# Two transformer layers: convolution, retention, forgetting and sparse attention, MLPs, normalisation

A Trainium2 kernel in Tile, and a series of changes to it. Each change is traced through the code, then its result is given.

Weights arrive group by group: `wdma` loads a raw tile, and `wsplit` forms a `hi` part on the Scalar engine and a `lo` remainder on the Vector engine, one group ahead of the matmuls that use it. `unit` issues the matmuls of one output block into PSUM and, after them, the evacuation that the previous unit left in `self.pend`; `later` holds a further deferred step in `self.wait`. In `l2_mix` the units are interleaved with ticks of `Attention`, which compute scores, a softmax, transposes and the product with `v` over successive ticks, ending in `hilo` writes to `self.y`. `l2_down` with `c == 3` adds the last MLP output to `self.x2n`, collects sums of squares in `self.ssf`, and `scaled` normalises and stores each row block of 128. Semaphores between engines are derived from the recorded accesses to each tile, and a tile takes a slot of its tag at its first write.

## The inputs

The reference program's inputs, by name, type and shape:

~~~text
x: float32 [1, 512, 1024]
norm1_g: float32 [1024]
w_in: float32 [1024, 3584]
conv_w: float32 [3, 512]
conv_norm_g: float32 [512]
ret_norm_g: float32 [512]
w_out: float32 [1024, 1024]
norm2_g: float32 [1024]
w_up: float32 [1024, 4096]
w_down: float32 [4096, 1024]
final_norm_g: float32 [1024]
c_2: float32 [1, 1024]
w_ada_2: float32 [1024, 6144]
b_ada_2: float32 [6144]
g_norm1_2: float32 [1024]
w_in_2: float32 [1024, 5452]
b_forget_2: float32 [8]
rel_bias_2: float32 [32, 8]
w_branch_fox_2: float32 [512, 1024]
w_branch_dsa_2: float32 [512, 1024]
w_out_2: float32 [1024, 1024]
g_norm2_2: float32 [1024]
w_mlp1_2: float32 [1024, 4096]
w_mlp2_2: float32 [4096, 1024]
g_final_2: float32 [1024]
~~~

## The kernel

This version passes the check below. Parts that the changes do not touch are left out, as marked.

~~~python
import numpy as np
import concourse.bass as bass
from concourse import mybir
F32 = mybir.dt.float32
F32R = mybir.dt.float32r
AF = mybir.ActivationFunctionType
OP = mybir.AluOpType
AX = mybir.AxisListType
S = 512
D = 1024
NT = S // 128
KT = D // 128
EPS = 1e-6
NEG = -1.0e30
LOWEST = -3.0e38
N_OUT = (1, S, D)
LAG = 3
WARM = 10
RATE = (0.55, 0.8)
VECS = [("norm1_g", 8), ("conv_w", 12), ("conv_norm_g", 4), ("norm2_g", 8), ("final_norm_g", 8),
        ("g_norm1_2", 8), ("g_norm2_2", 8), ("b_ada_2", 48)]
VOFF, _o = {}, 0
for _n, _c in VECS:
    VOFF[_n] = _o
    _o += _c
NV = _o
def weight_groups():
    g = []
    def full(key, w, c0, n, r0=0):
        for j in range(n):
            g.append(((key, j), w, r0, 8, c0 + 256 * j, 256))
    full("rq", "w_in", 1536, 2)
    full("rk", "w_in", 2048, 2)
    full("rv", "w_in", 2560, 2)
    full("rg", "w_in", 3072, 2)
    for half in range(2):
        for key, c0 in (("cc", 512), ("ch", 1024), ("cb", 0)):
            g.append(((key, half), "w_in", 0, 8, c0 + 256 * half, 256))
    full("wo", "w_out", 0, 4)
    for up, down in (((0, 1), 0), ((2,), 1), ((3,), 2), ((), 3)):
        for c in up:
            full("up%d" % c, "w_up", 1024 * c, 4)
        full("dn%d" % down, "w_down", 0, 4, 1024 * down)
    full("qi", "w_in_2", 3080, 1)
    for j in range(2):
        g.append((("qf", j), "w_in_2", 0, 8, 256 * j, 256))
# ... lines 47 to 65 left out
GROUPS = weight_groups()
GIDX = {k[0]: j for j, k in enumerate(GROUPS)}
# ... lines 68 to 114 left out
def dap(ap, off, dims):
    return bass.AP(tensor=ap.tensor, offset=ap.offset + off, ap=dims)
class Kern:
    def __init__(self, nc, tc, I, out, dbg=None):
        self.nc, self.tc, self.I, self.out, self.dbg = nc, tc, I, out, dbg
        self.gdma, self.gsplit = {}, {}
        self.y, self.qkv, self.gates = {}, {}, {}
        self.pend = self.wait = None
        self.banks = []
    def S8(self, shape, dt=F32, name="s8t"):
        return self.s8.tile(shape, dt, tag="s8", name=name)
    def act(self, nk, dt, name):
        aps = []
        for t0 in range(0, nk, 4):
            t = self.S8([128, min(4, nk - t0), S], dt, name)
            aps += [t[:, j, :] for j in range(min(4, nk - t0))]
        return aps
    def W5(self, name, dt=F32, n=S):
        return self.wk.tile([128, n], dt, tag="w5", name=name)
    def X4(self, name, n=D):
        return self.wk.tile([128, n], F32, tag="x4", bufs=3, name=name)
    def P(self, tag, name):
        return self.ps.tile([128, S], F32, tag=tag, bufs={"M": 3, "A": 2, "B": 2, "C": 1}[tag], name=name)
    def small(self, n, name):
        return self.sm.tile([128, n], F32, tag="sm", name=name)
    def dump(self, name, aps):
        if self.dbg is None or name not in self.dbg:
            return
        for j, ap in enumerate(aps):
            self.nc.gpsimd.dma_start(self.dbg[name][j], ap if ap.dtype == F32 else ap.bitcast(F32))
    def col(self, name, j=0, n=1):
        o = VOFF[name] + j
        return self.V[:, o:o + n]
    def wdma(self, j):
        if j >= len(GROUPS) or j in self.gdma:
            return
        nk, ncol = GROUPS[j][3], GROUPS[j][5]
        if GROUPS[j][0] == ("qi", 0):
            raw = self.S8([128, nk, ncol], F32, "raw")
        else:
            raw = self.wp.tile([128, nk, ncol], F32, tag="raw", bufs=2, name="raw")
        self.nc.sync.dma_start(raw, self.I["wts"][j].rearrange("p (k c) -> p k c", k=nk))
        self.gdma[j] = raw
    def wsplit(self, j, part, parts=2, by_k=False):
        if j >= len(GROUPS):
            return
        nc = self.nc
        self.wdma(j)
        raw = self.gdma[j]
        nk, ncol = GROUPS[j][3], GROUPS[j][5]
        if j not in self.gsplit:
            if GROUPS[j][0] in (("rq", 0), ("qi", 0), ("m0", 0), ("m0", 1)):
                hi, lo = (self.S8([128, nk, ncol], F32R, "wqi") for _ in range(2))
            else:
                hi = self.wp.tile([128, nk, ncol], F32R, tag="whi", bufs=2, name="whi")
                lo = self.wp.tile([128, nk, ncol], F32R, tag="wlo", bufs=2, name="wlo")
            self.gsplit[j] = (hi, lo, set())
        hi, lo, done = self.gsplit[j]
        if (part, parts) in done:
            return
        done.add((part, parts))
        if by_k:
            ks = slice(part * nk // parts, (part + 1) * nk // parts)
            a, b, c = raw[:, ks, :], hi[:, ks, :], lo[:, ks, :]
        else:
            cs = slice(part * ncol // parts, (part + 1) * ncol // parts) if part >= 0 else slice(0, ncol)
            a, b, c = raw[:, :, cs], hi[:, :, cs], lo[:, :, cs]
        if part < 0:
            g = self.gB[:, 0, GROUPS[j][4] + cs.start:GROUPS[j][4] + cs.stop]
            nc.vector.tensor_tensor(a, a, g.unsqueeze(1).to_broadcast([128, nk, cs.stop - cs.start]), op=OP.mult)
            return
        nc.scalar.activation(b, a, AF.Copy)
        nc.vector.tensor_tensor(c, a, b.bitcast(F32), op=OP.subtract)
    def group(self, key):
        j = GIDX[key]
        for p in range(2):
            if j not in self.gsplit or len(self.gsplit[j][2]) < 2:
                self.wsplit(j, p)
        self.wdma(j + 1)
        return self.gsplit[j][0], self.gsplit[j][1]
    def mm3(self, ps, lh, ll, rh, rl, start, stop):
        mm = self.nc.tensor.matmul
        mm(ps, lh, rh, start=start, stop=False)
        mm(ps, lh, rl, start=False, stop=False)
        mm(ps, ll, rh, start=False, stop=stop)
    def tiles_T(self, cols, xh, xl, ts=slice(0, S), ks=None, part=(True, True), pss=None):
        nk = cols[0][0].shape[1]
        ks = list(range(nk)) if ks is None else ks
        n = ts.stop - ts.start
        if pss is None:
            pss = [self.P(self.banks.pop(0) if self.banks else "M" if j < 3 else "C", "mmps")[:, :n]
                   for j in range(len(cols))]
        for k in ks:
            for ps, (hi, lo, m) in zip(pss, cols):
                cs = slice(m * 128, (m + 1) * 128)
                self.mm3(ps, hi[:, k, cs], lo[:, k, cs], xh[k][:, ts], xl[k][:, ts],
                         part[0] and k == ks[0], part[1] and k == ks[-1])
        return pss
    def tile_N(self, ps, hi, lo, i, xh, xl, k0=0, nk=8, start=True, stop=True):
        mm = self.nc.tensor.matmul
        ts = slice(i * 128, (i + 1) * 128)
        for k in range(nk):
            mm(ps, xh[k0 + k][:, ts], hi[:, k, :], start=start and k == 0, stop=False)
            mm(ps, xl[k0 + k][:, ts], hi[:, k, :], start=False, stop=False)
            mm(ps, xh[k0 + k][:, ts], lo[:, k, :], start=False, stop=stop and k == nk - 1)
    def units_T(self, key, xh, xl, evac, m0=0):
        j = GIDX[key]
        nm = GROUPS[j][5] // 128
        def make(m):
            def mm():
                hi, lo = self.group(key)
                ps, = self.tiles_T([(hi, lo, m)], xh, xl)
                return lambda: evac(m0 + m, ps)
            return mm, [(j + 1, p) for p in range(2) if m == p * (nm // 2)], nm == 4
        return [make(m) for m in range(nm)]
    def units_N(self, key, xh, xl, evac):
        j = GIDX[key]
        def make(b):
            def mm():
                hi, lo = self.group(key)
                ps = self.P("M", "mmps")
                for t in range(2):
                    self.tile_N(ps[:, 256 * t:256 * t + 256], hi, lo, 2 * b + t, xh, xl)
                return lambda: evac(b, ps)
            return mm, [(j + 1, b)], False
        return [make(b) for b in range(2)]
    def later(self, f=None):
        w, self.wait = self.wait, f
        if w:
            w()
    def flush(self):
        if self.pend:
            self.pend()
            self.pend = None
    def unit(self, u, front=None, fill=None, chain=None):
        if front:
            front()
        ev = u[0]()
        if chain:
            chain.chain_a()
        for j, p in u[1]:
            if p or chain:
                self.wsplit(j, p)
        if chain:
            chain.chain_b()
        self.flush()
        for j, p in u[1]:
            self.wsplit(j, p)
        if fill:
            fill()
        self.pend = ev
    def rstd(self, dst, ss, n, width, bias=EPS):
        ms = self.small(width, "ms")
        if isinstance(bias, float):
            self.nc.vector.tensor_scalar(ms, ss, 1.0 / n, bias, op0=OP.mult, op1=OP.add)
        else:
            self.nc.vector.scalar_tensor_tensor(ms, ss, 1.0 / n, bias, op0=OP.mult, op1=OP.add)
        self.nc.gpsimd.tensor_tensor(dst, ms, self.mhalf[:, :width], op=OP.pow)
    def colsum(self, ps1, sq, i):
        self.nc.tensor.matmul(ps1, sq[:, i * 128:(i + 1) * 128], self.ones[:, 0:1], start=True, stop=True)
    def hilo(self, hi, lo, src, scale=None):
        nc = self.nc
        if scale is None:
            nc.scalar.activation(hi, src, AF.Copy)
            nc.vector.tensor_tensor(lo, src, hi.bitcast(F32), op=OP.subtract)
        else:
            nc.scalar.mul(hi, src, scale)
            nc.vector.scalar_tensor_tensor(lo, src, scale, hi.bitcast(F32), op0=OP.mult, op1=OP.subtract)
    def bcast_cols(self, cols, tag, name):
        ps = self.P(tag, name)
        for i in range(cols.shape[1]):
            self.nc.tensor.transpose(ps[:, i * 128:(i + 1) * 128], cols[:, i:i + 1].to_broadcast([128, 128]),
                                     self.ident)
        return ps[:, :128 * cols.shape[1]]
# ... lines 289 to 300 left out
    def start(self):
        nc, I, cp = self.nc, self.I, self.cp
        self.ones = cp.tile([128, 128], F32, name="ones")
        nc.vector.memset(self.ones, 1.0)
        self.mhalf = cp.tile([128, 16], F32, name="mhalf")
# ... lines 306 to 312 left out
        C = cp.tile([128, NV + 258], F32, name="C")
# ... lines 314 to 319 left out
        for g in range(2):
            raw.append(self.wp.tile([128, 8, 256], F32, tag="raw", bufs=2, name="raw"))
# ... lines 322 to 334 left out
        def square(k):
            if k == 0:
                nc.scalar.activation(ssq, self.h[k], AF.Square)
            else:
                sq = self.W5("sq1")
                nc.scalar.activation(sq, self.h[k], AF.Square)
                self.later(lambda: nc.vector.tensor_tensor(ssq, sq, ssq, op=OP.add))
# ... lines 342 to 361 left out
    def stats1(self, ssq):
        nc, cp = self.nc, self.cp
        self.rs, self.rsh = cp.tile([128, 4], F32, name="rs1"), cp.tile([128, 4], F32, name="rsh1")
# ... lines 365 to 387 left out
        def late_loads():
            nc.gpsimd.dma_start(self.dec, self.I["k_dec"].rearrange("p (h s) -> p h s", h=4))
            rg["b"] = self.W5("rgb")
            nc.gpsimd.dma_start(rg["b"], dap(self.I["ret_norm_g"], 0, [[0, 128], [1, S]]))
        def ev_rope(dst):
            def ev(m, ps):
                t1, t2 = self.W5("rp1"), self.W5("rp2")
                nc.scalar.copy(t2[0:64], ps[64:128])
                nc.scalar.copy(t2[64:128], ps[0:64])
                nc.vector.tensor_tensor(t1, ps, cosT, op=OP.mult)
                nc.vector.tensor_tensor(t2, t2, sinT, op=OP.mult)
                nc.vector.tensor_tensor(dst[m], t1, t2, op=OP.add)
            return ev
        def ev_v(g):
            def ev(b, ps):
                for t in range(2):
                    i = 2 * b + t
                    nc.scalar.mul(self.rv[:, i, g * 256:(g + 1) * 256], ps[:, 256 * t:256 * t + 256],
                                  self.rs[:, i:i + 1])
            return ev
        def ev_g(g):
            def ev(b, ps):
                cs = slice(g * 256, (g + 1) * 256)
                for t in range(2):
                    i = 2 * b + t
                    p = ps[:, 256 * t:256 * t + 256]
                    w = self.W5("th", n=256)
                    nc.scalar.activation(w, p, AF.Tanh, scale=self.rsh[:, i:i + 1])
                    nc.vector.scalar_tensor_tensor(w, w, 1.0, p, op0=OP.add, op1=OP.mult)
                    nc.vector.scalar_tensor_tensor(self.G[:, i, cs], w, self.rsh[:, i:i + 1], rg["b"][:, cs],
                                                   op0=OP.mult, op1=OP.mult)
            return ev
        def ev_cc(j, ps):
            t = self.W5("cp", n=S + 2)
            nc.vector.memset(t[:, 0:2], 0.0)
            nc.vector.tensor_tensor(t[:, 2:], ps, self.rBB, op=OP.mult)
            prod[j] = t
# ... lines 425 to 434 left out
        def ev_cb(j, ps):
            y = cv[j]
            nc.vector.tensor_tensor(y, ps, y, op=OP.mult)
            csq[j] = self.W5("csq")
            nc.scalar.activation(csq[j], y, AF.Square)
# ... lines 440 to 507 left out
        def plan(g, *slots):
            for n in slots:
                side.setdefault(n, []).append(lambda: next(g))
# ... lines 511 to 533 left out
    def ada_start(self):
        self.cB = self.X4("cB")
        self.nc.gpsimd.dma_start(self.cB, dap(self.I["c_2"], 0, [[0, 128], [1, D]]))
        self.adac = self.cp.tile([128, 48], F32, name="adacc")
        self.adaj = 0
        self.adaw = {}
    def ada_load(self, j):
        if j < 48:
            self.adaw[j] = self.X4("adaw")
            self.nc.gpsimd.dma_start(self.adaw[j], self.I["w_ada_t"][j])
# ... lines 544 to 556 left out
    def ada_end(self):
        nc = self.nc
        self.ada = self.cp.tile([128, 48], F32, name="ada")
        nc.vector.tensor_tensor(self.ada, self.adac, self.col("b_ada_2", 0, 48), op=OP.add)
        self.cg1 = self.cp.tile([128, 8], F32, name="cg1")
# ... lines 562 to 564 left out
        self.cg2 = self.cp.tile([128, 8], F32, name="cg2")
        nc.vector.scalar_tensor_tensor(self.cg2, self.ada[:, 32:40], 1.0, self.col("g_norm2_2", 0, 8),
                                       op0=OP.add, op1=OP.mult)
        self.gh = self.cp.tile([128, 8], F32, name="gh")
# ... lines 569 to 574 left out
        def ev(m, ps):
            h = self.h[m]
            nc.vector.tensor_tensor(h, ps, h, op=OP.add)
            self.hilo(self.u2h[m], self.u2l[m], h, self.col("norm2_g", m))
            if m == 0:
                nc.scalar.activation(self.ssq, h, AF.Square)
            else:
                sq = self.W5("sq")
                nc.scalar.activation(sq, h, AF.Square)
                nc.vector.tensor_tensor(self.ssq, sq, self.ssq, op=OP.add)
# ... lines 585 to 620 left out
    def up_evac(self, hh, hl, by=None):
        nc = self.nc
        def ev(m, ps, ts=slice(0, S)):
            r = self.W5("relu")[:, :ts.stop - ts.start]
            if by is None:
                nc.scalar.activation(r, ps, AF.Relu)
                nc.vector.tensor_tensor(r, r, r, op=OP.mult)
            else:
                nc.vector.scalar_tensor_tensor(r, ps, 0.0, by, op0=OP.max, op1=OP.mult)
                nc.vector.scalar_tensor_tensor(r, ps, 0.0, r, op0=OP.max, op1=OP.mult)
            nc.scalar.activation(hh[m][:, ts], r, AF.Copy)
            nc.vector.tensor_tensor(hl[m][:, ts], r, hh[m].bitcast(F32)[:, ts], op=OP.subtract)
        return ev
    def mlp_up(self, key, c, uh, ul, store, skip=0, by=None):
        if c not in store:
            store[c] = (self.act(8, F32R, "hdh"), self.act(8, F32R, "hdl"))
        ev = self.up_evac(*store[c], by=by)
        return [u for g in range(skip, 4) for u in self.units_T((key % c, g), uh, ul, ev, 2 * g)]
    def l1_down(self, c, store, acc):
        nc = self.nc
        hh, hl = store[c]
        def ev(m, ps, ts=slice(0, S)):
            h = self.h[m]
            if c == 0:
                nc.scalar.copy(acc[m], ps)
            elif c == 1:
                nc.vector.tensor_tensor(acc[m], ps, acc[m], op=OP.add)
            elif c == 2:
                nc.vector.tensor_tensor(acc[m], ps, acc[m], op=OP.add)
                nc.vector.tensor_tensor(acc[m], acc[m], self.r2B, op=OP.mult)
                nc.vector.tensor_tensor(h, acc[m], h, op=OP.add)
            else:
                nc.vector.tensor_tensor(h, ps, h, op=OP.add)
                self.squares(m, h)
# ... lines 655 to 699 left out
    def boundary(self):
# ... lines 701 to 704 left out
        TS = [slice(0, 256), slice(256, 512)]
        fg = self.col("final_norm_g", 0, 8)
        pss, r1, rf, pb = {}, {}, {}, {}
        def mm(m, th):
            hi, lo = self.gsplit[GIDX["dn3", m // 2]][:2]
            if th == 0:
                pss[m] = self.P("M" if m < 7 else "C", "mmps")
            self.tiles_T([(hi, lo, m % 2)], hh, hl, TS[th], pss=[pss[m][:, TS[th]]])
        def ev(m, th):
            ts = TS[th]
            sq = self.W5("sqh").rearrange("p (w c) -> p w c", w=2)
            h = self.h[m][:, ts]
            nc.vector.tensor_tensor(h, pss[m][:, ts], h, op=OP.add)
            nc.scalar.activation(sq[:, 0], h, AF.Square)
            nc.scalar.activation(sq[:, 1], h, AF.Square, scale=fg[:, m:m + 1])
            self.later(lambda: nc.vector.tensor_tensor(self.sqs[:, :, ts], sq, self.sqs[:, :, ts], op=OP.add))
        def stats(th):
# ... lines 722 to 726 left out
            rf[th] = self.cp.tile([128, 2], F32, name="rf%d" % th)
# ... lines 728 to 731 left out
        def spread(th):
            pb[th] = self.bcast_cols(r1[th], "B", "r1B")
        def apply(th, ks):
            ts = TS[th]
            self.norm_apply([(uh[k][:, ts], ul[k][:, ts], self.h[k][:, ts], self.cg1[:, k:k + 1], pb[th],
                              self.ada[:, k:k + 1]) for k in ks])
        def split(key):
            for p in range(2):
                self.wsplit(GIDX[key], p)
        self.group(("dn3", 2))
        for m in (4, 5):
            mm(m, 0)
        self.flush()
        split(("dn3", 3))
        ev(4, 0)
        ev(5, 0)
        self.wdma(GIDX["qf", 0])
        for m in (6, 7):
            mm(m, 0)
            ev(m, 0)
        self.later()
        mm(4, 1)
        stats(0)
        ev(4, 1)
        mm(5, 1)
        spread(0)
        ev(5, 1)
        apply(0, range(0, 4))
        mm(6, 1)
        ev(6, 1)
        apply(0, range(4, 5))
        mm(7, 1)
        ev(7, 1)
        self.later()
        apply(0, range(5, 7))
        qg = self.gsplit[GIDX["qi", 0]]
        cols = [(self.shi, self.slo, 0), (qg[0], qg[1], 0), (qg[0], qg[1], 1)]
        qi = self.S8([128, 3, S], F32, "qi")
        self.qi, self.kk = qi[:, 0:2], qi[:, 2]
        self.sf = self.W5("sf")
        def first_evac(th, pss):
            nc.scalar.copy(self.sf[:, TS[th]], pss[0])
            for m in range(2):
                nc.scalar.copy(self.qi[:, m, TS[th]], pss[1 + m])
        p0 = self.tiles_T(cols, uh, ul, TS[0], ks=[0, 1, 2, 3], part=(True, False))
        stats(1)
        apply(0, range(7, 8))
        self.tiles_T(cols, uh, ul, TS[0], ks=[4, 5, 6], part=(False, False), pss=p0)
        spread(1)
        self.tiles_T(cols, uh, ul, TS[0], ks=[7], part=(False, True), pss=p0)
        apply(1, range(KT))
        first_evac(0, p0)
        p1 = self.tiles_T(cols, uh, ul, TS[1], pss=[self.P(t, "mmps")[:, :256] for t in "CAB"])
        split(("qf", 0))
        def rest():
            first_evac(1, p1)
            nc.vector.tensor_copy(self.kk[0:64], self.sf[0:64])
            nc.vector.tensor_copy(self.kk[64:128], self.sf[0:64])
        self.pend = rest
        self.rfs = rf
        self.dump("h2", self.h)
    def final_norm1(self):
        nc = self.nc
        pf = self.P("B", "rfBp")
        for th in range(2):
            for i in range(2):
                nc.tensor.transpose(pf[:, (2 * th + i) * 128:(2 * th + i + 1) * 128],
                                    self.rfs[th][:, i:i + 1].to_broadcast([128, 128]), self.ident)
        for k in range(KT):
            nc.vector.scalar_tensor_tensor(self.h[k], self.h[k], self.col("final_norm_g", k), pf,
                                           op0=OP.mult, op1=OP.mult)
            nc.gpsimd.dma_start(self.x1d[k], self.h[k])
            if k % 2:
                yield
# ... lines 806 to 814 left out
    def l2_forget(self):
# ... lines 816 to 818 left out
        R = slice(96, 104)
# ... lines 820 to 836 left out
        self.wi = self.l2.tile([128, NT, 4], F32, tag="wi", name="wi")
# ... lines 838 to 842 left out
        self.Ft = self.l2.tile([128, NT, 8], F32, tag="Ft", name="Ft")
        nc.vector.tensor_copy(self.Ft, pF.rearrange("p (i c) -> p i c", i=NT)[:, :, 96:104])
        yield
    def bias_load(self):
        nc, I = self.nc, self.I
        self.rb = self.l2.tile([32, 8], F32, tag="rb", name="rb")
# ... lines 849 to 851 left out
        self.bf = self.l2.tile([128, 1], F32, tag="bf", name="bf")
# ... lines 853 to 861 left out
    def l2_select(self):
        nc = self.nc
        self.sel = self.S8([128, 3, S], F32, "sel")
        for i in (3, 2, 1):
            W = 128 * (i + 1)
            isc = self.W5("isc")
            for hd in range(4):
                R = slice(64 * (hd % 2), 64 * (hd % 2) + 64)
# ... lines 870 to 883 left out
            for r in range(16):
                m8 = self.sm.tile([128, 8], F32, tag="m8", bufs=2, name="m8")
# ... lines 886 to 893 left out
    def heads(self, kind, order):
# ... lines 895 to 899 left out
        def evq(m, ps):
            nc.scalar.mul(q[m], ps, 0.125)
        def evk(m, ps):
            nc.scalar.copy(k[m], ps)
        def evv(g):
            return lambda b, ps: nc.scalar.copy(v[:, 2 * b:2 * b + 2, g * 256:(g + 1) * 256],
                                                ps.rearrange("p (t c) -> p t c", t=2))
        for o in order:
# ... lines 908 to 913 left out
    def gate_units(self, kind):
        g = self.gates[kind] = self.act(KT, F32, "g" + kind)
        ev = lambda m, ps: self.nc.scalar.activation(g[m], ps, AF.Tanh, scale=0.5)
        return [u for j in range(4) for u in self.units_T(("g" + kind, j), self.uh, self.ul, ev, 2 * j)]
    def yacts(self, kind):
        self.y[kind] = (self.act(4, F32R, "y%sh" % kind), self.act(4, F32R, "y%sl" % kind))
    def l2_mix(self):
# ... lines 921 to 925 left out
        def ev_bf(m, ps):
            g = self.gates["f"][m]
            nc.vector.scalar_tensor_tensor(g, g, 1.0, ps, op0=OP.add, op1=OP.mult)
        for j in range(2):
            units += self.units_T(("bf", j), *self.y["f"], ev_bf, 4 * j)
        units += self.gate_units("d")
        self.yacts("d")
        at = Attention(self)
        fn, fg, sel = self.final_norm1(), self.l2_forget(), self.l2_select()
        step = lambda g, n: sum(1 for _ in zip(range(n), g))
        n0, credit, selecting = 6, 0.0, True
        for n, u in enumerate(units):
            tick = False
            if n >= n0:
                credit += (0.5 if u[2] else 1.0) * (RATE[0] if selecting else RATE[1])
                if credit >= 0.99:
                    credit -= 1.0
                    tick = True
            def front(n=n, tick=tick):
                if n in (1, 4):
                    step(fg, 1)
                if tick:
                    at.front()
            def fill(n=n, tick=tick):
                nonlocal selecting
                if n == 0:
                    step(fg, 1)
                if n == n0 - 3:
                    at.bias(0)
                if n < 4:
                    step(fn, 1)
                if n >= 1 and selecting:
                    selecting = step(sel, 2 if n < 4 or tick else 3) > 0
                if selecting and at.n == 11:
                    step(sel, 1000)
                    selecting = False
            self.unit(u, front, fill=fill, chain=at if tick else None)
        self.flush()
        while not at.done():
            at.front()
            at.chain_a()
            at.chain_b()
    def l2_merge(self):
        nc = self.nc
        self.mh, self.ml = self.act(KT, F32R, "mh"), self.act(KT, F32R, "ml")
        self.x2 = self.act(KT, F32, "x2")
        def ev(m, ps):
            t = self.W5("br")
            nc.vector.scalar_tensor_tensor(t, self.gates["d"][m], 1.0, ps, op0=OP.add, op1=OP.mult)
            nc.vector.tensor_tensor(t, t, self.gates["f"][m], op=OP.add)
            self.hilo(self.mh[m], self.ml[m], t)
        k = 0
        self.banks = list("AABBMMMCAA")
        for j in range(2):
            for u in self.units_T(("bd", j), *self.y["d"], ev, 4 * j):
                self.unit(u)
                nc.gpsimd.dma_start(self.x2[k], self.x1d[k])
                k += 1
    def l2_wout(self):
        nc = self.nc
        self.sqc = self.W5("sqc")
        TS = [slice(0, 256), slice(256, 512)]
        pss, r, pb = {}, {}, {}
        def ev(m, ps):
            x = self.x2[m]
            nc.vector.scalar_tensor_tensor(x, ps, self.gh[:, m:m + 1], x, op0=OP.mult, op1=OP.add)
            if m == 0:
                nc.scalar.activation(self.sqc, x, AF.Square)
            else:
                s = self.W5("sq2")
                nc.scalar.activation(s, x, AF.Square)
                self.later(lambda: nc.vector.tensor_tensor(self.sqc, s, self.sqc, op=OP.add))
        def evh(m, th):
            ts = TS[th]
            x = self.x2[m][:, ts]
            q = self.W5("sqh")[:, :256]
            nc.vector.scalar_tensor_tensor(x, pss[m][:, ts], self.gh[:, m:m + 1], x, op0=OP.mult, op1=OP.add)
            nc.scalar.activation(q, x, AF.Square)
            self.later(lambda: nc.vector.tensor_tensor(self.sqc[:, ts], q, self.sqc[:, ts], op=OP.add))
        def mm(m, th):
            hi, lo = self.gsplit[GIDX["wo2", m // 2]][:2]
            if th == 0:
                pss[m] = self.P("M" if m < 7 else "C", "mmps")
            self.tiles_T([(hi, lo, m % 2)], self.mh, self.ml, TS[th], pss=[pss[m][:, TS[th]]])
        def stats(th):
            ps = self.P("A", "nst")
            for i in range(2):
                self.colsum(ps[:, i:i + 1], self.sqc, 2 * th + i)
            r[th] = self.small(2, "r22")
            self.rstd(r[th], ps[:, 0:2], D, 2)
        def spread(th):
            pb[th] = self.bcast_cols(r[th], "B", "r2Bp")
        def apply(th, ks):
            ts = TS[th]
            self.norm_apply([(uh[k][:, ts], ul[k][:, ts], self.x2[k][:, ts], self.cg2[:, k:k + 1], pb[th],
                              self.ada[:, 24 + k:25 + k]) for k in ks])
        def split(key):
            for p in range(2):
                self.wsplit(GIDX[key], p)
# ... lines 1025 to 1086 left out
        pd = self.tiles_T(c1, uh, ul, TS[1])
        self.pend = lambda: [upv(2 + m, pd[m], TS[1]) for m in range(2)]
        self.dump("x2", self.x2)
        return store
    def x2_natural(self):
        nc = self.nc
        self.x2n = [self.S8([128, 2, D], F32, "x2n") for _ in range(2)]
        for i in range(NT):
            for hf in range(2):
                ps = self.P("AB"[hf], "x2T")
                for j in range(4):
                    nc.tensor.transpose(ps[:, j * 128:(j + 1) * 128], self.x2[4 * hf + j][:, i * 128:(i + 1) * 128],
                                        self.ident)
                nc.scalar.copy(self.x2n[i // 2][:, i % 2, hf * 512:(hf + 1) * 512], ps)
            yield
        self.gB = self.S8([128, 2, D], F32, "gB")
        nc.gpsimd.dma_start(self.gB[:, 1, :], dap(self.I["g_final_2"], 0, [[0, 128], [1, D]]))
        for hf in range(2):
            nc.scalar.copy(self.gB[:, 0, hf * 512:(hf + 1) * 512],
                           self.bcast_cols(self.ada[:, 40 + 4 * hf:44 + 4 * hf], "AB"[hf], "g2p"))
        yield
    def l2_down(self, c, store):
        nc = self.nc
        hh, hl = store[c]
        last = c == 3
        if last:
            self.ssf, self.base = self.l2.tile([128, 12], F32, name="ssf"), self.l2.tile([128, 4], F32, name="base")
        units = []
        for hf in range(2):
            cs = slice(hf * 512, (hf + 1) * 512)
            pss = {}
            def make(kk, i, hf=hf, cs=cs, pss=pss):
                key = ("o%d" % c, 2 * hf + kk)
                halves = last and hf == 1 and i == NT - 1
                def residual(ps, cs, acc):
                    n = cs.stop - cs.start
                    t = self.W5("dt")[:, :n]
                    x = self.x2n[i // 2][:, i % 2, cs]
                    if last:
                        nc.vector.tensor_tensor(x, ps, x, op=OP.add)
                    else:
                        nc.vector.tensor_tensor(t, ps, self.gB[:, 0, cs], op=OP.mult)
                        nc.vector.tensor_tensor(x, t, x, op=OP.add)
                    if last:
                        nc.scalar.activation(t, x, AF.Square, accum_out=self.ssf[:, acc:acc + 1])
                def ev():
                    if kk == 0 or halves:
                        return
                    self.later()
                    residual(pss[i], cs, 3 * i + hf)
                    self.later()
                    if last:
                        self.scaled(i, hf)
                def mm():
                    hi, lo = self.group(key)
                    if kk == 0:
                        pss[i] = [self.P(t, "dn")[:, :256] for t in "MC"] if halves else self.P("AB"[i // 2], "dn")
                    if not halves:
                        self.tile_N(pss[i], hi, lo, i, hh, hl, 4 * kk, 4, start=(kk == 0), stop=(kk == 1))
                        return ev
                    for b in range(2):
                        bs = slice(256 * b, 256 * b + 256)
                        self.tile_N(pss[i][b], hi[:, :, bs], lo[:, :, bs], i, hh, hl, 4 * kk, 4, start=(kk == 0),
                                    stop=(kk == 1))
                        if kk == 1:
                            if b == 0:
                                self.flush()
                            residual(pss[i][b], slice(cs.start + 256 * b, cs.start + 256 * b + 256), 3 * i + 1 + b)
                            self.later()
                    if kk == 1:
                        self.scaled(i, 1)
                    return ev
                nxt = GIDX[key] + 1
                if nxt < len(GROUPS) and GROUPS[nxt][0][0] == "o3":
                    return mm, [(nxt, i - 1)] if i < 3 else [], True
                return mm, [(nxt, i // 2)] if i % 2 == 0 else [], True
            units += [make(kk, i) for kk in range(2) for i in range(NT)]
        return units
    def scaled(self, i, hf):
        nc = self.nc
        x = self.x2n[i // 2][:, i % 2, :]
        g = self.gB[:, 1, :]
        ss = self.ssf[:, 3 * i:3 * i + 3]
        base = self.base[:, i:i + 1]
        final = i == NT - 1
        cs = slice(512 * hf, 512 * hf + 512)
        (nc.gpsimd if hf and i < NT - 2 else nc.vector).tensor_tensor(x[:, cs], x[:, cs], g[:, cs], op=OP.mult)
        if hf == 0:
            nc.vector.tensor_scalar(base, ss[:, 0:1], 1.0 / D, EPS, op0=OP.mult, op1=OP.add)
            return
        ms, r = self.small(1, "ms"), self.small(1, "fr")
        of = self.out.rearrange("b s d -> (b s) d")[i * 128:(i + 1) * 128, :]
        def rstd():
            if final:
                nc.vector.scalar_tensor_tensor(base, ss[:, 1:2], 1.0 / D, base, op0=OP.mult, op1=OP.add)
            k = 2 if final else 1
            nc.vector.scalar_tensor_tensor(ms, ss[:, k:k + 1], 1.0 / D, base, op0=OP.mult, op1=OP.add)
            nc.gpsimd.tensor_tensor(r, ms, self.mhalf[:, 0:1], op=OP.pow)
            self.wait = end
        def end():
            nc.vector.tensor_scalar(x[:, 512:], x[:, 512:], r, None, op0=OP.mult)
            nc.scalar.mul(x[:, :512], x[:, :512], r)
            if final:
                nc.sync.dma_start(of[:, 512:], x[:, 512:])
                nc.scalar.dma_start(of[:, :512], x[:, :512])
            else:
                nc.sync.dma_start(of, x)
        self.wait = rstd
        if final:
            self.later()
            self.later()
    def l2_mlp(self, store):
        up = lambda c, **k: self.mlp_up("m%d", c, self.uh, self.ul, store, **k)
        dn = lambda c: self.l2_down(c, store)
        xn = self.x2_natural()
        for n, f in enumerate((lambda: up(0, skip=2), lambda: up(1), lambda: dn(0), lambda: up(2), lambda: dn(1),
                               lambda: up(3), lambda: dn(2), lambda: dn(3))):
            for j, u in enumerate(f()):
                if n == 0 and j < 4:
                    next(xn)
                if n == 1 and j == 0:
                    next(xn)
                self.unit(u)
        self.flush()
    def build(self, upto=99):
        tc = self.tc
        from contextlib import ExitStack
        with ExitStack() as st:
            P = lambda name, bufs, **kw: st.enter_context(tc.tile_pool(name=name, bufs=bufs, **kw))
# ... lines 1216 to 1222 left out
            self.x1d = [dr.tile([128, S], F32, name="x1d%d" % k) for k in range(KT)]
            self.fd = dr.tile([8, S], F32, name="fd")
            self.bd = dr.tile([8, 640], F32, name="bd")
            self.ps = P("ps", 1, space=bass.MemoryType.PSUM)
            st.enter_context(tc.manual_schedule())
            p0 = self.start()
            tails = self.l1_inproj(p0)
# ... lines 1230 to 1242 left out
class Attention:
    def __init__(self, K):
        self.K, self.nc = K, K.nc
        self.ticks = [(kind, a, ii) for kind in "fd" for a in range(4) for ii in ((3,), (2,), (1, 0))]
        self.n = 0
        self.lg, self.bh, self.PT, self.qk = {}, {}, {}, {}
        self.pv_at, self.yev = {}, None
    def done(self):
        return self.n > len(self.ticks) + 1
    def bias(self, t):
        if t >= len(self.ticks) or t % 3:
            return
        kind, a, _ = self.ticks[t]
        for h in (2 * a, 2 * a + 1):
            bh = self.bh[kind, h] = self.K.W5("bh")
            if kind == "f":
                self.nc.sync.dma_start(bh, dap(self.K.fd, h * S, [[0, 128], [1, S]]))
            else:
                self.nc.sync.dma_start(bh, dap(self.K.bd, h * 640, [[1, 128], [1, S]]))
    def parts(self, t):
        _, a, ii = self.ticks[t]
        r = []
# ... lines 1265 to 1270 left out
    def prep(self, t):
        if t >= len(self.ticks):
            return
        nc, K = self.nc, self.K
        kind = self.ticks[t][0]
        lg = self.lg[t] = K.X4("lg")
        for h, i, o, _, W in self.parts(t):
            d, bh = lg[:, o:o + W], self.bh[kind, h]
            if kind == "f":
                nc.scalar.activation(d, bh[:, :W], AF.Identity, bias=K.Ft[:, i, h:h + 1])
                nc.gpsimd.tensor_tensor(d[:, W - 128:], d[:, W - 128:], K.mask, op=OP.add)
            else:
                m = K.mask if i == 0 else K.sel[:, i - 1, :W]
                nc.vector.tensor_tensor(d, bh[:, W - 1::-1], m, op=OP.add)
    def front(self):
        nc, K, n = self.nc, self.K, self.n
        if n == 0:
            self.prep(0)
        if n < len(self.ticks):
            kind, a, ii = self.ticks[n]
            q, k, _ = K.qkv[kind]
            self.qk[n] = [K.P("A", "qk") for _ in range(2)]
            o = 0
            for i in ii:
                W = 128 * (i + 1)
                for par in range(2):
                    R = slice(64 * par, 64 * par + 64)
                    nc.tensor.matmul(self.qk[n][par][:, o:o + W], q[a][R, i * 128:(i + 1) * 128], k[a][R, :W],
                                     start=True, stop=True)
                o += W
        if n - 2 in self.pv_at:
            kind, a = self.pv_at.pop(n - 2)
            v = K.qkv[kind][2]
            po = K.P("C", "po")
            for j in range(NT):
                for par in range(2):
                    h = 2 * a + par
                    nc.tensor.matmul(po[64 * par:64 * par + 64, j * 128:], v[:, j, h * 64:(h + 1) * 64],
                                     self.PT[kind, h][:, j, j * 128:], start=(j == 0), stop=(j == NT - 1),
                                     skip_group_check=True)
            yh, yl = K.y[kind]
            self.yev = lambda a=a: K.hilo(yh[a], yl[a], po)
        self.tev = []
        if 0 <= n - 1 < len(self.ticks):
            kind, a, ii = self.ticks[n - 1]
            lg = self.lg.pop(n - 1)
            if ii[0] == 3:
                for h in (2 * a, 2 * a + 1):
                    self.PT[kind, h] = K.S8([128, NT, S], F32, "PT")
            pts = [K.P("B", "ptT") for _ in range(2)]
            for h, i, o, b, W in self.parts(n - 1):
                pt = pts[h % 2]
                for j in range(i + 1):
                    nc.tensor.transpose(pt[:, b + j * 128:b + (j + 1) * 128], lg[:, o + j * 128:o + (j + 1) * 128],
                                        K.ident)
                self.tev.append((self.PT[kind, h][:, 0:i + 1, i * 128:(i + 1) * 128],
                                 pt[:, b:b + W].rearrange("p (j c) -> p j c", c=128)))
            if ii[0] == 1:
                self.pv_at[n - 1] = (kind, a)
    def chain_a(self):
        nc, K, n = self.nc, self.K, self.n
        self.now = []
        if n < len(self.ticks):
            lg, qk = self.lg[n], self.qk.pop(n)
            for h, i, o, b, W in self.parts(n):
                st = K.sm.tile([128, 4], F32, tag="st", bufs=8, name="st")
                self.now.append((lg[:, o:o + W], qk[h % 2][:, b:b + W], st))
        for d, ps, st in self.now:
            nc.vector.tensor_tensor_reduce(out=d, in0=ps, in1=d, op0=OP.add, op1=OP.min, scale=-1.0, scalar=-LOWEST,
                                           accum_out=st[:, 0:1])
        for d, ps, st in self.now:
            nc.scalar.activation(d, d, AF.Exp, bias=st[:, 0:1], scale=-1.0, accum_out=st[:, 1:2])
    def chain_b(self):
        nc, K, n = self.nc, self.K, self.n
        for j, (dst, src) in enumerate(self.tev):
            (nc.scalar.copy if j % 2 == 0 else nc.vector.tensor_copy)(dst, src)
        if self.yev:
            self.yev()
            self.yev = None
        for d, ps, st in self.now:
            nc.vector.reciprocal(st[:, 2:3], st[:, 1:2])
            nc.vector.tensor_scalar(d, d, st[:, 2:3], None, op0=OP.mult)
        self.bias(n + 2)
        self.prep(n + 1)
        self.n += 1
_INS = ["x", "norm1_g", "w_in", "conv_w", "conv_norm_g", "ret_norm_g", "w_out", "norm2_g", "w_up", "w_down",
        "final_norm_g", "c_2", "w_ada_2", "b_ada_2", "g_norm1_2", "w_in_2", "b_forget_2", "rel_bias_2",
        "w_branch_fox_2", "w_branch_dsa_2", "w_out_2", "g_norm2_2", "w_mlp1_2", "w_mlp2_2", "g_final_2"]
def kernel(**inputs):
    import concourse.bacc as bacc
    import concourse.tile as tile
# ... lines 1362 to 1364 left out
    I = {n: nc.dram_tensor(n, a.shape, mybir.dt.from_np(a.dtype), kind="ExternalInput").ap()
         for n, a in arrays.items()}
    out = nc.dram_tensor("out_0", N_OUT, F32, kind="ExternalOutput").ap()
# ... lines 1368 to 1372 left out
~~~

## The check

Each version is built for the chip and then run in the instruction-level simulator with its race detector on. The run must end, and the outputs must be finite and agree with the reference within bounds. A version can fail by a data race (a PSUM bank conflict among them), a semaphore race, a deadlock, NaN or inf, wrong values, a read of memory that it has not written, or a refusal by the build. The simulator fills memory that was never written with NaN and refuses most reads of bytes that still belong to an earlier tile. Tile gives a tile its slot at its first write; tiles of one tag take their slots in the order in which the code first writes them, while other ready work may be reordered; a deadlock over slots is found when the kernel is built.

## Change 1, to the kernel above

~~~diff
--- before.py
+++ after.py
@@ -1151,8 +1151,11 @@
                         if kk == 1:
                             if b == 0:
                                 self.flush()
+                            else:
+                                self.later()
                             residual(pss[i][b], slice(cs.start + 256 * b, cs.start + 256 * b + 256), 3 * i + 1 + b)
-                            self.later()
+                            if b == 0:
+                                self.later()
                     if kk == 1:
                         self.scaled(i, 1)
                     return ev
~~~

For the last row's second half, the change moves the second `self.later()` call ahead of the second quarter's `residual` and keeps the first call after the first quarter's. Two things are to be checked: whether the preceding row's `rstd` and `end` have both run before `scaled(i, 1)` assigns `self.wait`, and whether every `self.ssf` column is written by `residual` before an `rstd` reads it.

When the last row's `mm` reaches `kk == 1`, `self.pend` is row 2's `ev`, and `self.flush()` at `b == 0` runs it. Its first `self.later()` runs row 1's `rstd`, which sets `self.wait = end`; its second runs that `end`; `scaled(2, 1)` then assigns row 2's `rstd`. After quarter 0's `residual`, `self.later()` runs this `rstd` and leaves row 2's `end`. At `b == 1` the `else` branch runs that `end`. `self.wait` is therefore None when `scaled(i, 1)` assigns row 3's `rstd`, and no step is overwritten.

Row 2's `rstd` reads `ss[:, 1:2]`, column 7, and a `base` made from column 6. Column 6 was written in the first half and column 7 by row 2's `residual` inside the flush. Row 3's quarters write columns 10 and 11 through `3 * i + 1 + b`, and `scaled(3, 0)` made `base` from column 9. Row 3's `rstd` runs only in the first of the two `self.later()` calls at the end of `scaled`, behind both quarters, so every column it reads has been written.

Verdict: it passes the check.

Result: the version passed the check.

## Change 2, to the kernel above

~~~diff
--- before.py
+++ after.py
@@ -177,12 +177,8 @@
             ks = slice(part * nk // parts, (part + 1) * nk // parts)
             a, b, c = raw[:, ks, :], hi[:, ks, :], lo[:, ks, :]
         else:
-            cs = slice(part * ncol // parts, (part + 1) * ncol // parts) if part >= 0 else slice(0, ncol)
+            cs = slice(part * ncol // parts, (part + 1) * ncol // parts)
             a, b, c = raw[:, :, cs], hi[:, :, cs], lo[:, :, cs]
-        if part < 0:
-            g = self.gB[:, 0, GROUPS[j][4] + cs.start:GROUPS[j][4] + cs.stop]
-            nc.vector.tensor_tensor(a, a, g.unsqueeze(1).to_broadcast([128, nk, cs.stop - cs.start]), op=OP.mult)
-            return
         nc.scalar.activation(b, a, AF.Copy)
         nc.vector.tensor_tensor(c, a, b.bitcast(F32), op=OP.subtract)
     def group(self, key):
@@ -239,9 +235,9 @@
             return mm, [(j + 1, b)], False
         return [make(b) for b in range(2)]
     def later(self, f=None):
-        w, self.wait = self.wait, f
-        if w:
-            w()
+        if self.wait:
+            self.wait()
+        self.wait = f
     def flush(self):
         if self.pend:
             self.pend()
@@ -1122,19 +1118,16 @@
                     n = cs.stop - cs.start
                     t = self.W5("dt")[:, :n]
                     x = self.x2n[i // 2][:, i % 2, cs]
-                    if last:
-                        nc.vector.tensor_tensor(x, ps, x, op=OP.add)
-                    else:
-                        nc.vector.tensor_tensor(t, ps, self.gB[:, 0, cs], op=OP.mult)
-                        nc.vector.tensor_tensor(x, t, x, op=OP.add)
+                    nc.vector.tensor_tensor(t, ps, self.gB[:, 0, cs], op=OP.mult)
+                    nc.vector.tensor_tensor(x, t, x, op=OP.add)
                     if last:
                         nc.scalar.activation(t, x, AF.Square, accum_out=self.ssf[:, acc:acc + 1])
                 def ev():
                     if kk == 0 or halves:
                         return
-                    self.later()
                     residual(pss[i], cs, 3 * i + hf)
-                    self.later()
+                    if last and hf:
+                        self.later()
                     if last:
                         self.scaled(i, hf)
                 def mm():
@@ -1151,50 +1144,46 @@
                         if kk == 1:
                             if b == 0:
                                 self.flush()
+                            if b:
+                                self.later()
                             residual(pss[i][b], slice(cs.start + 256 * b, cs.start + 256 * b + 256), 3 * i + 1 + b)
-                            self.later()
-                    if kk == 1:
-                        self.scaled(i, 1)
+                            self.scaled(i, 1 + b)
                     return ev
-                nxt = GIDX[key] + 1
-                if nxt < len(GROUPS) and GROUPS[nxt][0][0] == "o3":
-                    return mm, [(nxt, i - 1)] if i < 3 else [], True
-                return mm, [(nxt, i // 2)] if i % 2 == 0 else [], True
+                return mm, [(GIDX[key] + 1, i // 2)] if i % 2 == 0 else [], True
             units += [make(kk, i) for kk in range(2) for i in range(NT)]
         return units
-    def scaled(self, i, hf):
+    def scaled(self, i, part):
         nc = self.nc
         x = self.x2n[i // 2][:, i % 2, :]
         g = self.gB[:, 1, :]
         ss = self.ssf[:, 3 * i:3 * i + 3]
         base = self.base[:, i:i + 1]
         final = i == NT - 1
-        cs = slice(512 * hf, 512 * hf + 512)
-        (nc.gpsimd if hf and i < NT - 2 else nc.vector).tensor_tensor(x[:, cs], x[:, cs], g[:, cs], op=OP.mult)
-        if hf == 0:
+        if part == 0:
             nc.vector.tensor_scalar(base, ss[:, 0:1], 1.0 / D, EPS, op0=OP.mult, op1=OP.add)
+            nc.vector.tensor_tensor(x[:, :512], x[:, :512], g[:, :512], op=OP.mult)
+            return
+        if final and part == 1:
+            nc.vector.scalar_tensor_tensor(base, ss[:, 1:2], 1.0 / D, base, op0=OP.mult, op1=OP.add)
+            nc.vector.tensor_tensor(x[:, 512:768], x[:, 512:768], g[:, 512:768], op=OP.mult)
             return
         ms, r = self.small(1, "ms"), self.small(1, "fr")
+        nc.vector.scalar_tensor_tensor(ms, ss[:, part:part + 1], 1.0 / D, base, op0=OP.mult, op1=OP.add)
+        nc.gpsimd.tensor_tensor(r, ms, self.mhalf[:, 0:1], op=OP.pow)
         of = self.out.rearrange("b s d -> (b s) d")[i * 128:(i + 1) * 128, :]
-        def rstd():
-            if final:
-                nc.vector.scalar_tensor_tensor(base, ss[:, 1:2], 1.0 / D, base, op0=OP.mult, op1=OP.add)
-            k = 2 if final else 1
-            nc.vector.scalar_tensor_tensor(ms, ss[:, k:k + 1], 1.0 / D, base, op0=OP.mult, op1=OP.add)
-            nc.gpsimd.tensor_tensor(r, ms, self.mhalf[:, 0:1], op=OP.pow)
-            self.wait = end
+        if final:
+            nc.vector.tensor_tensor(x[:, 768:], x[:, 768:], g[:, 768:], op=OP.mult)
+            nc.vector.tensor_scalar(x[:, 512:], x[:, 512:], r, None, op0=OP.mult)
+            nc.sync.dma_start(of[:, 512:], x[:, 512:])
+            nc.scalar.mul(x[:, :512], x[:, :512], r)
+            nc.scalar.dma_start(of[:, :512], x[:, :512])
+            return
+        (nc.vector if i == NT - 2 else nc.gpsimd).tensor_tensor(x[:, 512:], x[:, 512:], g[:, 512:], op=OP.mult)
         def end():
             nc.vector.tensor_scalar(x[:, 512:], x[:, 512:], r, None, op0=OP.mult)
             nc.scalar.mul(x[:, :512], x[:, :512], r)
-            if final:
-                nc.sync.dma_start(of[:, 512:], x[:, 512:])
-                nc.scalar.dma_start(of[:, :512], x[:, :512])
-            else:
-                nc.sync.dma_start(of, x)
-        self.wait = rstd
-        if final:
-            self.later()
-            self.later()
+            nc.sync.dma_start(of, x)
+        self.later(end)
     def l2_mlp(self, store):
         up = lambda c, **k: self.mlp_up("m%d", c, self.uh, self.ul, store, **k)
         dn = lambda c: self.l2_down(c, store)
~~~

The change multiplies by `self.gB` in `residual` instead of folding it into the last down weights, and rewrites `later` and `scaled` with one deferred step per row. Two things are to be checked: whether every row's `end` runs once, after its `r` is computed, and whether `residual` squares each part of `x` before `scaled` multiplies that part by `g`.

For rows 0 to 2, `scaled(i, 1)` issues the writes of `ms` and `r`, then defines `end` and calls `self.later(end)`, so `r` precedes its readers. Row 0's `ev` calls `self.later()`, which leaves `self.wait` None, and then stores its `end`. Row 1's `self.later()` runs row 0's `end`; row 2's `ev`, run by `self.flush()` at `b == 0`, runs row 1's. Row 2's `end` runs under `if b:`. Row 3 stores in its own `final` branch. No `end` assigns `self.wait`, so each runs exactly once.

`residual` forms `x` from `t` and ends with `AF.Square` over the same `cs`; `scaled` for that part is called after it. Rows 0 to 2 use columns `3 * i` and `3 * i + 1` for halves of 512. Row 3 uses column 9 for `:512`, 10 for `512:768` and 11 for `768:`, and parts 0, 1 and 2 multiply exactly those ranges. The multiply overwrites bytes that the square reads, so it is ordered behind it, and every sum is taken without `g`.

Verdict: it passes the check.

Result: the version passed the check.

## Change 3, on top of change 2

This one passes the check and is taken as given; a later change starts from it.

~~~diff
--- before.py
+++ after.py
@@ -16,7 +16,7 @@
 N_OUT = (1, S, D)
 LAG = 3
 WARM = 10
-RATE = (0.55, 0.8)
+RATE = (0.52, 0.8)
 VECS = [("norm1_g", 8), ("conv_w", 12), ("conv_norm_g", 4), ("norm2_g", 8), ("final_norm_g", 8),
         ("g_norm1_2", 8), ("g_norm2_2", 8), ("b_ada_2", 48)]
 VOFF, _o = {}, 0
@@ -952,10 +952,12 @@
                     step(fn, 1)
                 if n >= 1 and selecting:
                     selecting = step(sel, 2 if n < 4 or tick else 3) > 0
+                    if not selecting: print('SELDONE',n,at.n)
                 if selecting and at.n == 11:
                     step(sel, 1000)
                     selecting = False
             self.unit(u, front, fill=fill, chain=at if tick else None)
+        print('END',at.n,len(at.ticks),selecting)
         self.flush()
         while not at.done():
             at.front()
@@ -1325,10 +1327,11 @@
                 st = K.sm.tile([128, 4], F32, tag="st", bufs=8, name="st")
                 self.now.append((lg[:, o:o + W], qk[h % 2][:, b:b + W], st))
         for d, ps, st in self.now:
-            nc.vector.tensor_tensor_reduce(out=d, in0=ps, in1=d, op0=OP.add, op1=OP.min, scale=-1.0, scalar=-LOWEST,
+            nc.vector.tensor_tensor_reduce(out=d, in0=ps, in1=d, op0=OP.add, op1=OP.max, scale=1.0, scalar=LOWEST,
                                            accum_out=st[:, 0:1])
+            nc.vector.tensor_scalar(st[:, 1:2], st[:, 0:1], -1.0, None, op0=OP.mult)
         for d, ps, st in self.now:
-            nc.scalar.activation(d, d, AF.Exp, bias=st[:, 0:1], scale=-1.0, accum_out=st[:, 1:2])
+            nc.scalar.activation(d, d, AF.Exp, bias=st[:, 1:2], accum_out=st[:, 2:3])
     def chain_b(self):
         nc, K, n = self.nc, self.K, self.n
         for j, (dst, src) in enumerate(self.tev):
@@ -1337,8 +1340,8 @@
             self.yev()
             self.yev = None
         for d, ps, st in self.now:
-            nc.vector.reciprocal(st[:, 2:3], st[:, 1:2])
-            nc.vector.tensor_scalar(d, d, st[:, 2:3], None, op0=OP.mult)
+            nc.vector.reciprocal(st[:, 3:4], st[:, 2:3])
+            nc.vector.tensor_scalar(d, d, st[:, 3:4], None, op0=OP.mult)
         self.bias(n + 2)
         self.prep(n + 1)
         self.n += 1
~~~

## Change 4, on top of change 3

~~~diff
--- before.py
+++ after.py
@@ -952,12 +952,10 @@
                     step(fn, 1)
                 if n >= 1 and selecting:
                     selecting = step(sel, 2 if n < 4 or tick else 3) > 0
-                    if not selecting: print('SELDONE',n,at.n)
                 if selecting and at.n == 11:
                     step(sel, 1000)
                     selecting = False
             self.unit(u, front, fill=fill, chain=at if tick else None)
-        print('END',at.n,len(at.ticks),selecting)
         self.flush()
         while not at.done():
             at.front()
@@ -1300,7 +1298,7 @@
                                      self.PT[kind, h][:, j, j * 128:], start=(j == 0), stop=(j == NT - 1),
                                      skip_group_check=True)
             yh, yl = K.y[kind]
-            self.yev = lambda a=a: K.hilo(yh[a], yl[a], po)
+            self.yev = lambda: K.hilo(yh[a], yl[a], po)
         self.tev = []
         if 0 <= n - 1 < len(self.ticks):
             kind, a, ii = self.ticks[n - 1]
@@ -1340,8 +1338,8 @@
             self.yev()
             self.yev = None
         for d, ps, st in self.now:
-            nc.vector.reciprocal(st[:, 3:4], st[:, 2:3])
-            nc.vector.tensor_scalar(d, d, st[:, 3:4], None, op0=OP.mult)
+            nc.vector.reciprocal(st[:, 2:3], st[:, 1:2])
+            nc.vector.tensor_scalar(d, d, st[:, 2:3], None, op0=OP.mult)
         self.bias(n + 2)
         self.prep(n + 1)
         self.n += 1
~~~

The change removes the two prints, drops the default argument from the `self.yev` lambda, and moves `reciprocal` and the normalising multiply down one `st` column. Two things are to be checked: whether `reciprocal` reads the `st` column into which the `AF.Exp` activation's `accum_out` puts the row sum, and whether `a` still names the head pair in `po` when `self.yev` runs.

In the version it starts from, `chain_a` writes the maximum to `st[:, 0:1]`, its negation to `st[:, 1:2]`, and the sum from `AF.Exp` to `st[:, 2:3]`. The new `nc.vector.reciprocal(st[:, 2:3], st[:, 1:2])` inverts the negated maximum and overwrites the sum. This makes the probabilities wrong, but column 1 has been written, so the read is allowed and only the final comparison could show it.

`front` fills `po` for tick t at `n` = t + 2, binds `yh, yl`, and then rebinds `a` from `self.ticks[n - 1]`, which is tick t + 1. The lambda reads `a` in `chain_b`. For the `"d"` pairs t is 14, 17, 20 and 23. Ticks 15, 18 and 21 give `a` = 1, 2 and 3; at t = 23, `n - 1` is 24, past the list, and `a` stays 3. `hilo` thus writes planes 1, 2, 3 and 3.

Plane 0 of the single `ydh` tile gets nothing, and its bytes in the shared `s8` slot still belong to an earlier tile. The `("bd", j)` units start `tiles_T` at `k` = 0 and read it. A chip would multiply stale data.

Verdict: it reads memory that it has not written, or goes out of bounds.

Result: the version read memory that it had not written, or went out of bounds.

~~~text
RuntimeError: Attempt to read data for sbuf tensor ydh_4591 (id: 448) accessed memory that's potentially conflicting with
  - PT_6547 (line 125, 
~~~

## Change 5, to the kernel above

~~~diff
--- before.py
+++ after.py
@@ -1132,10 +1132,9 @@
                 def ev():
                     if kk == 0 or halves:
                         return
-                    self.later()
                     residual(pss[i], cs, 3 * i + hf)
-                    self.later()
                     if last:
+                        self.later()
                         self.scaled(i, hf)
                 def mm():
                     hi, lo = self.group(key)
~~~

In `ev` of `l2_down`, the change removes the `self.later()` before `residual` and makes the one after it conditional on `last`. Two things are to be checked: whether each row's `rstd` and `end` have both run before `scaled` assigns `self.wait` for the next row, and whether each `self.ssf` column is written by `residual` before an `rstd` reads it.

`later` empties `self.wait` before it calls what was held, and `rstd` ends with `self.wait = end`, so a row needs two `self.later()` calls to be finished. In the second half, `ev` now makes one, between `residual` and `scaled`. `scaled(0, 1)` assigns row 0's `rstd`. In row 1's `ev` the single call runs it, which stores row 0's `end`; `scaled(1, 1)` then executes `self.wait = rstd` and drops that `end`. Row 2's `ev`, run by `self.flush()` in the last `mm`, drops row 1's `end` in the same manner. Row 2 itself is finished by the two `self.later()` calls of row 3's quarters, and row 3 by those in `scaled`.

The `self.ssf` columns are in order: `residual` writes column `3 * i + hf` before `scaled` even defines the `rstd` that reads it.

For rows 0 and 1 `nc.sync.dma_start(of, x)` stands only in the lost `end`. The first 256 of the 512 rows of `out` are never stored and keep the NaN of unwritten memory.

Verdict: it produces NaN or inf.

Result: the version produced NaN or inf.

~~~text
output 0 (1, 512, 1024): relative error nan (under 2e-2 is asked for); farthest at (0, 0, 0): nan for -1.6719441413879395; 262144 of 524288 elements are not finite
~~~

## Change 6, on top of change 2

~~~diff
--- before.py
+++ after.py
@@ -179,6 +179,9 @@
         else:
             cs = slice(part * ncol // parts, (part + 1) * ncol // parts)
             a, b, c = raw[:, :, cs], hi[:, :, cs], lo[:, :, cs]
+        if GROUPS[j][0][0] == "o3":
+            g = self.gB[:, 0, GROUPS[j][4] + cs.start:GROUPS[j][4] + cs.stop]
+            nc.vector.tensor_tensor(a, a, g.unsqueeze(1).to_broadcast([128, nk, cs.stop - cs.start]), op=OP.mult)
         nc.scalar.activation(b, a, AF.Copy)
         nc.vector.tensor_tensor(c, a, b.bitcast(F32), op=OP.subtract)
     def group(self, key):
@@ -1118,8 +1121,11 @@
                     n = cs.stop - cs.start
                     t = self.W5("dt")[:, :n]
                     x = self.x2n[i // 2][:, i % 2, cs]
-                    nc.vector.tensor_tensor(t, ps, self.gB[:, 0, cs], op=OP.mult)
-                    nc.vector.tensor_tensor(x, t, x, op=OP.add)
+                    if last:
+                        nc.vector.tensor_tensor(x, ps, x, op=OP.add)
+                    else:
+                        nc.vector.tensor_tensor(t, ps, self.gB[:, 0, cs], op=OP.mult)
+                        nc.vector.tensor_tensor(x, t, x, op=OP.add)
                     if last:
                         nc.scalar.activation(t, x, AF.Square, accum_out=self.ssf[:, acc:acc + 1])
                 def ev():
~~~

The change multiplies the raw `o3` weights by `self.gB` inside `wsplit` and omits that factor from `residual` when `last` holds. Two things are to be checked: whether `self.gB[:, 0]` is written before the first `o3` `wsplit` reads it, and whether every `o3` weight column is multiplied exactly once, by its own column of `self.gB`, before its `hi` and `lo` are formed.

`x2_natural` yields once for each of four `i`, then writes `self.gB`. `l2_mlp` steps it for the four units of `up(0, skip=2)` and a fifth time at `n == 1`, `j == 0`, before that unit. `unit` splits only one group ahead. The kernel printed above also drops the factor from `residual` when `last`, and gives `o3` weights theirs only by part -1 from `[(nxt, i - 1)]` in `l2_down`; the group ahead of `("o3", 0)` is therefore a down group. `dn(0)` follows `up(1)` in the tuple, so `self.gB[:, 0]` is written first.

An `o3` group is 512 columns wide, the two `bs` slices of 256. Parts 0 and 1 cover 0:256 and 256:512, and `done` returns on a repeat, so each raw column is multiplied once, in place. The `AF.Copy` and the subtraction follow on the same bytes `a`. The slice of `self.gB` starts at `GROUPS[j][4] + cs.start`, where `GROUPS[j][4]` is the column offset in the group's tuple, and a weight's column is its output's column. Other groups skip the branch, and `residual` still scales them.

Verdict: it passes the check.

Result: the version passed the check.

## Change 7, to the kernel above

~~~diff
--- before.py
+++ after.py
@@ -1149,6 +1149,7 @@
                         self.tile_N(pss[i][b], hi[:, :, bs], lo[:, :, bs], i, hh, hl, 4 * kk, 4, start=(kk == 0),
                                     stop=(kk == 1))
                         if kk == 1:
+                            self.later()
                             if b == 0:
                                 self.flush()
                             residual(pss[i][b], slice(cs.start + 256 * b, cs.start + 256 * b + 256), 3 * i + 1 + b)
~~~

The change adds a `self.later()` call at the start of each quarter's evacuation in the last row's second half, ahead of `self.flush()` in the first quarter. Two things are to be checked: whether each `rstd` runs only after `residual` has written the `self.ssf` columns it reads, and whether each earlier row's `end` runs before `scaled` next assigns `self.wait`.

When the last `mm` reaches `kk == 1`, `self.wait` holds row 1's `rstd` and `self.pend` holds row 2's `ev`. The added call at `b == 0` runs row 1's `rstd`, which reads `ss[:, 1:2]`, column 4, and a `base` made from column 3; row 1's `residual` calls wrote both, each before its `scaled`. Row 2's `rstd` runs in the `self.later()` after quarter 0, and column 7 was written by `residual` inside the flush just before. Row 3's `rstd` runs inside `scaled(3, 1)`, after both quarters have written columns 10 and 11.

The added call leaves row 1's `end` in `self.wait`. In the flushed `ev` the first `self.later()` runs it, the second finds None, and `scaled(2, 1)` assigns row 2's `rstd` to an empty `self.wait`. The call after quarter 0 turns that into row 2's `end`, and the added call at `b == 1` runs it. The call after quarter 1 finds None, so `scaled(3, 1)` overwrites nothing, and its own two calls run row 3's `rstd` and `end`.

Verdict: it passes the check.

Result: the version passed the check.
